# A change to a kernel

A Trainium2 kernel in raw Bass. Each change is traced through the code before it is run; then its result is given, and at the end why.

## The inputs

From the reference program:

~~~python
D_MODEL = 1024
BATCH = 1
SEQ = 1024
DEPTH = 1
MIX_WIDTH = D_MODEL
ATTN_WIDTH = MIX_WIDTH // 2
RET_WIDTH = MIX_WIDTH - ATTN_WIDTH
HEAD_DIM = 64
N_Q_HEADS = ATTN_WIDTH // HEAD_DIM
N_KV_HEADS = 2
GQA_GROUP = N_Q_HEADS // N_KV_HEADS
WINDOW = 128
BLOCK = 128
RET_HEADS = 4
RET_DK = RET_WIDTH // RET_HEADS
RET_DV = RET_WIDTH // RET_HEADS
CHUNK = 128
D_FF = 4 * D_MODEL
EPS = 1e-6
NEG_INF = -1e30
IN_SPLITS = (ATTN_WIDTH, N_KV_HEADS * HEAD_DIM, N_KV_HEADS * HEAD_DIM, RET_HEADS * RET_DK, RET_HEADS * RET_DK, RET_HEADS * RET_DV, RET_WIDTH)
IN_WIDTH = ATTN_WIDTH + 2 * N_KV_HEADS * HEAD_DIM + 2 * RET_HEADS * RET_DK + RET_HEADS * RET_DV + RET_WIDTH
kernel_name = 'hybrid_swa_sink_retention_adaln_block'
_drawn_inputs = setup_inputs
def setup_inputs(seed: int = 0) -> dict:
    key = jax.random.key(seed)
    ks = jax.random.split(key, 14)
    f32 = jnp.float32
    def normal(k, shape, scale):
        return jax.random.normal(k, shape, f32) * scale
    return {
        'x': normal(ks[0], (BATCH, SEQ, D_MODEL), 1.0),
        'c': normal(ks[1], (BATCH, D_MODEL), 1.0),
        'norm1_g': 1.0 + normal(ks[2], (DEPTH, D_MODEL), 0.05),
        'norm2_g': 1.0 + normal(ks[3], (DEPTH, D_MODEL), 0.05),
        'w_ada': normal(ks[4], (DEPTH, D_MODEL, 6 * D_MODEL), 0.5 * D_MODEL ** -0.5),
        'b_ada': normal(ks[5], (DEPTH, 6 * D_MODEL), 0.02),
        'w_in': normal(ks[6], (DEPTH, D_MODEL, IN_WIDTH), D_MODEL ** -0.5),
        'q_norm_g': 1.0 + normal(ks[7], (DEPTH, HEAD_DIM), 0.05),
        'k_norm_g': 1.0 + normal(ks[8], (DEPTH, HEAD_DIM), 0.05),
        'sinks': normal(ks[9], (DEPTH, N_Q_HEADS), 0.5),
        'ret_norm_g': 1.0 + normal(ks[10], (DEPTH, RET_WIDTH), 0.05),
        'w_out': normal(ks[11], (DEPTH, MIX_WIDTH, D_MODEL), MIX_WIDTH ** -0.5),
        'w_mlp1': normal(ks[12], (DEPTH, D_MODEL, D_FF), D_MODEL ** -0.5),
        'w_mlp2': normal(ks[13], (DEPTH, D_FF, D_MODEL), D_FF ** -0.5),
    }
def setup_inputs(seed=0):
    import zlib
    import numpy as np
    out = dict(_drawn_inputs(seed))
    spreads = {}
    factors = {'norm1_g': 3.787,
     'q_norm_g': 8.0,
     'k_norm_g': 8.0,
     'sinks': 200.0,
     'ret_norm_g': 7.364,
     'norm2_g': 8.0}
    for name, (base, spread) in spreads.items():
        noise = np.random.default_rng([zlib.crc32(name.encode()), seed]).standard_normal(out[name].shape)
        drawn = base * np.exp(spread * noise) if base else spread * noise
        out[name] = __import__('jax').numpy.asarray(drawn.astype(out[name].dtype))
    for name, factor in factors.items():
        out[name] = (out[name] * factor).astype(out[name].dtype)
    return out
~~~

## The kernel

This version passes the check below. Parts that the changes do not touch are left out, as marked.

~~~python
from contextlib import ExitStack
import concourse.bass as bass
from concourse import mybir
F32 = mybir.dt.float32
F32R = mybir.dt.float32r
ALU = mybir.AluOpType
ACT = mybir.ActivationFunctionType
AX_X = mybir.AxisListType.X
P = 128
D = 1024
S = 1024
KT = D // P
NB = S // P
HALF = 512
# ... lines 15 to 23 left out
N_OUT = D // P
XS = 4
HK = KT // 2
PAIRS = 16
CHUNK_PAIRS = 4
CHUNKS = PAIRS // CHUNK_PAIRS
# ... lines 30 to 34 left out
B11, B21, T2, T1, T3, B22, NT4 = range(7)
A11, A12, S2, S1, S3, S4, A22 = range(7)
# ... lines 37 to 56 left out
UP_SUMS = [("e25", 0), ("c22", 0), ("c11", 1), ("c11", 0), ("c12", 0), ("e25", 1), ("c22", 1), ("c21", 0), ("c12", 1),
           ("c21", 1), ("c11", 2)]
SQUARES = [("b22", 0), ("b11", 0), ("b12", 0), ("b21", 0), ("b22", 1), ("b11", 1), ("b12", 1)]
for _p in range(2, PAIRS):
    _more = _p + 1 < PAIRS
    UP_COPIES += [("e1", _p + 1)] * _more + [("e5", _p), ("e2", _p)]
    UP_SUMS += [("c11", _p + 1)] * _more + [("e25", _p), ("c22", _p), ("c12", _p), ("c21", _p)]
    SQUARES += [("b21", _p - 1)] + [("b11", 2)] * (_p == 2) + [("b11", _p + 1)] * _more + [("b22", _p), ("b12", _p)]
SQUARES += [("b21", PAIRS - 1)]
def count(table, name, p):
# ... lines 67 to 73 stand in the diff
C_W = 1552
V_C, V_BADA, V_N1, V_N2, V_RET, V_QG, V_KG, V_ROWS = 0, 8, 56, 64, 72, 76, 77, 78
def shape_constants():
    import numpy as np
    c = np.zeros((P, C_W), np.float64)
# ... lines 79 to 92 left out
def hybrid_layer(nc, x, c, norm1_g, norm2_g, w_ada, b_ada, w_in, q_norm_g, k_norm_g, sinks,
                 ret_norm_g, w_out, w_mlp1, w_mlp2, consts, x_spill, out):
    ctx = ExitStack()
    with ctx:
        KB = 1024
        BASE = 16512
        ACTS, REG, WTS, TMPB, TMP = BASE, BASE + 64 * KB, BASE + 160 * KB, BASE + 184 * KB, BASE + 200 * KB
        def at(name, shape, off, dt=F32):
            return nc.alloc_sbuf_tensor_at(name, [P] + shape, dt, offset=off)
        act_hi = at("act_hi", [KT, S], ACTS, F32R)
        act_lo = at("act_lo", [KT, S], ACTS + 32 * KB, F32R)
        proj = at("proj", [N_PROJ, S], REG + 8 * KB)
        x1t = at("x1t", [KT, S], REG)
        CMB = {B11: (ACTS, ACTS + 8 * KB), B22: (ACTS + 16 * KB, ACTS + 24 * KB), B21: (ACTS + 32 * KB, ACTS + 40 * KB),
               T3: (ACTS + 48 * KB, ACTS + 56 * KB), T1: (REG + 32 * KB, REG + 40 * KB), T2: (REG + 48 * KB, REG + 64 * KB),
               NT4: (REG + 56 * KB, REG + 72 * KB)}
        cmb_hi = [at(f"cmb_hi{i}", [HK, HALF], CMB[i][0], F32R) for i in range(7)]
        cmb_lo = [at(f"cmb_lo{i}", [HK, HALF], CMB[i][1], F32R) for i in range(7)]
        cmb_f = [at(f"cmb_f{i}", [HK, HALF], CMB[i][1]) for i in range(7)]
        wm_hi = at("wm_hi", [7 * HK, P], REG + 80 * KB, F32R)
        wm_lo = at("wm_lo", [7 * HK, P], WTS + 8 * KB, F32R)
        wm_f = at("wm_f", [7 * HK, P], WTS + 8 * KB)
        RAW = [[[WTS + (4 * o + 2 * l) * KB for l in range(2)] for o in range(2)],
# ... lines 116 to 121 stand in the diff
        w_lo = at("w_lo", [2, KT, P], WTS + 16 * KB, F32R)
        cst = at("cst", [C_W], TMP)
        small = {}
        o = TMP + C_W * 4
        for name, *shape in (("vec", V_ROWS), ("ct", KT), ("ada", 6 * KT), ("a1", KT), ("a2", KT), ("qg8", 1), ("eps", 1),
# ... lines 127 to 191 left out
        def sem(name):
            return ctx.enter_context(nc.semaphore(name))
# ... lines 194 to 205 left out
        s_evp, s_eva, s_evb, s_rel = (sem(n) for n in ("proj_stored", "out_a_added", "out_b_added", "relu_done"))
# ... lines 207 to 232 left out
        s_h2, s_f2, s_act2 = sem("normed2"), sem("normed2_shifted"), sem("normed2_split")
        s_tf, s_th, s_tl = sem("normed2_sums"), sem("normed2_sums_hi"), sem("normed2_sums_split")
        s_rawm = [sem("mlp_raw_loaded_0"), sem("mlp_raw_loaded_1")]
        s_s, s_whm, s_wlm = sem("weight_sums"), sem("mlp_weights_hi"), sem("mlp_weights_split")
# ... lines 237 to 242 stand in the diff
        out_t = out[0].rearrange("(b p) n -> p b n", p=P)
        block = ctx.enter_context(nc.Block())
        def wait(eng, s, v):
            if not isinstance(v, int) or v > 0:
                eng.wait_ge(s, v)
        def wait_used(eng, t):
            if t >= T_A:
                eng.wait_ge(s_mma, 3 if t == T_A else 2 * min(t - T_A + 1, N_OUT))
            elif t >= 0:
                eng.wait_ge(s_mmp, t + 1)
        def n_loads(t):
            return 2 if TQ <= t < TQ + GQA or T_A <= t < T_B else 1
        def loaded(t):
# ... lines 256 to 262 stand in the diff
            return 4 * (w - 1) + 2 * (i == A12)
        def blocks_of(i):
            return slice(HK * i, HK * (i + 1))
        def hi_of(w, i):
# ... lines 267 to 269 left out
        def slot_free(eng, w, i):
            if is_early(w, i):
                eng.wait_ge(s_mmb, N_OUT + early_tile(w, i) + 2)
            elif w:
# ... lines 274 to 290 left out
        def n_c11(p):
            return count(UP_SUMS, "c11", p)
# ... lines 293 to 298 left out
        def n_c21(p):
            return count(UP_SUMS, "c21", p)
        def n_b11(p):
            return count(SQUARES, "b11", p)
        def n_b22(p):
            return count(SQUARES, "b22", p)
        def n_b12(p):
            return count(SQUARES, "b12", p)
# ... lines 307 to 314 stand in the diff
                ("Z", False, 0, 1), ("X", False, 1, 0))
        ACC1 = 0
        NU = NB * NKV
        T_ATT = TQ + GQA
# ... lines 319 to 321 left out
        OUT_A = [(0, 0), (1, 0), (0, 1), (1, 1)] + [(m, half) for m in range(2, N_OUT) for half in range(2)]
        NORM2_UNITS = {N_OUT + 1: 1, N_OUT + 2: 1, N_OUT + 3: 1, N_OUT + 4: 1, N_OUT + 5: 1, N_OUT + 6: 1, N_OUT + 7: 2}
        assert sum(NORM2_UNITS.values()) == KT
        EARLY_HI = {4: [(0, A11), (0, A12)], 5: [(0, S1)], 6: [(0, S2)], 7: [(0, S4)], 8: [(0, S3), (0, A22)],
# ... lines 326 to 330 left out
        def _(sp):
            sp.dma_start(vrow[V_C:V_C + KT, :], c.rearrange("b (t p) -> (b t) p", p=P)).then_inc(s_c, 16)
            sp.dma_start(cst[:, 0:C_BLK], consts[:, 0:C_BLK]).then_inc(s_id, 16)
            for n in range(NB):
                if n >= XS:
                    sp.wait_ge(s_xtp, n - XS + 1)
                    sp.wait_ge(s_ssq, n - XS + 1)
                sp.dma_start(xin[:, n % XS, :], x[0, n * P:(n + 1) * P, :]).then_inc(s_xin[n], 16)
# ... lines 339 to 344 left out
            def load(slot, src, ks=KT):
                sp.dma_start(w_raw[:, slot, 0:ks, :], src).then_inc(s_raw[slot], 16)
            w_ada_k = w_ada[0].rearrange("(b p) n -> p b n", p=P)
            def load_rows(k):
                for j in range(2):
                    sp.dma_start(ada_rows[k][:, :, j, :], w_ada_k[:, :, j * D + k * P:j * D + (k + 1) * P]).then_inc(s_rows[k], 16)
# ... lines 351 to 363 left out
            for t in range(T_M):
                wait(sp, s_wlo, t - 1)
# ... lines 366 to 380 left out
                if t == 1:
                    for k in range(1, KT - 1):
                        load_rows(k)
                    sp.wait_ge(s_xtp, NB)
                    sp.wait_ge(s_ssq, NB)
                    load_rows(KT - 1)
                    sp.dma_start(cst[:, C_BLK:], consts[:, C_BLK:]).then_inc(s_cst, 16)
                if t == T_B + 2:
                    sp.wait_ge(s_mma, 2 * N_OUT)
                    sp.wait_ge(s_rt, NB)
                    sp.wait_ge(s_inn, NB)
                    sp.wait_ge(s_qd, NB - 1)
                    load_pair(0)
            sp.wait_ge(s_wlo, T_M)
            load_pair(1)
            def store(p, sem_done, dst, src):
                q, j = divmod(p, CHUNK_PAIRS)
                sp.dma_start(h_spill[q, dst, :, j, :].rearrange("i p n -> p i n"), stage[:, src, :]).then_inc(sem_done, 16)
            def store_b11(p):
                sp.wait_ge(s_sq, n_b11(p))
                store(p, s_stb11, slice(0, 1), slice(p % 2, p % 2 + 1))
            def store_b22(p):
                sp.wait_ge(s_sq, n_b22(p))
# ... lines 404 to 421 stand in the diff
                sp.wait_ge(s_wlm, SPLIT[p, A22])
                if p == 1:
                    sp.wait_ge(s_s, 4 * p + 4)
                load_pair(p + 2)
                if p == PAIRS - 1:
                    load_in_place(0, T3)
                    load_in_place(0, T2)
                if p:
                    store_sums(p - 1)
                    store_b21(p - 1)
                if p == 0:
                    store_b22(0)
# ... lines 434 to 446 stand in the diff
                        load_in_place(0, B21)
                    store_b22(p)
            for i in (B22, NT4):
                load_in_place(0, i)
            for w in range(PAIRS, 2 * PAIRS):
                q, pp = divmod(w - PAIRS, CHUNK_PAIRS)
                if w + 2 < 2 * PAIRS:
                    sp.wait_ge(s_wlm, SPLIT[w, A22])
                    load_pair(w + 2)
                if w == PAIRS + 1:
# ... lines 457 to 463 stand in the diff
                    load_combination(q + 1, B11, early[0])
                    load_combination(q + 1, B21, early[1])
                if pp == CHUNK_PAIRS - 1 and q + 1 < CHUNKS:
                    for i in (T2, T1, T3, B22, NT4):
                        load_in_place(q + 1, i)
            for i in range(4):
                sp.wait_ge(s_ost, KT - 1 + i)
                m, half = ((6, 0), (7, 1), (6, 1), (7, 0))[i]
                blocks = slice(half * NB // 2, (half + 1) * NB // 2)
                sp.dma_start(out_t[:, blocks, tokens(m)], ost[m][:, blocks, :]).then_inc(s_last, 16)
            sp.wait_ge(s_last, 64)
        @block.gpsimd
        def _(pool):
# ... lines 477 to 498 left out
            for u in range(4 * KT):
                load_ada2(u)
                if 2 <= u < KT + 2:
                    pool.dma_start(x_spill[u - 2], xt[:, u - 2, :]).then_inc(s_spill, 16)
            def back(m):
                pool.dma_start(x1t[:, m, :], x_spill[m]).then_inc(s_back[m], 16)
# ... lines 505 to 512 left out
            def q_decayed(n):
                wait(pool, s_o, n)
# ... lines 515 to 524 left out
            def weight_sum(w, i):
# ... lines 526 to 532 left out
                elif i == S2:
                    pool.wait_ge(s_s, 4 * w + sum_order(w).index(S1) + 1)
                    pool.tensor_tensor(out, s1, a11[:, :, :], ALU.subtract).then_inc(s_s, 1)
                elif i == S4:
                    pool.wait_ge(s_s, 4 * w + sum_order(w).index(S2) + 1)
                    pool.tensor_tensor(out, a12[:, :, :], s2, ALU.subtract).then_inc(s_s, 1)
                else:
                    pool.tensor_tensor(out, a11[:, :, :], a21[:, :, :], ALU.subtract).then_inc(s_s, 1)
# ... lines 541 to 562 left out
        def _(pe):
# ... lines 564 to 581 left out
            for n in range(NB):
                pe.wait_ge(s_xin[n], 16)
                wait(pe, s_xt, n - 1)
# ... lines 585 to 794 left out
            def x1_sums(half):
# ... lines 796 to 798 left out
                wait(pe, s_sd2, half)
# ... lines 800 to 803 left out
            def x1_spread(half):
                pe.wait_ge(s_diag2, half + 1)
                wait(pe, s_h2, half * KT)
                pe.matmul(ps[:, 6, :], ones[:, :], flat(diag2[:, :, :]), start=True, stop=True).then_inc(s_rinv2, 1)
            for b in range(2 * N_OUT):
# ... lines 809 to 811 left out
                if b < 2:
                    pe.wait_ge(s_eva, 2 * N_OUT - 1 + b)
                elif b < 4:
                    pe.wait_ge(s_kdn if b == 2 else s_rvn, NB)
                wait(pe, s_evb, b - 3)
# ... lines 817 to 848 left out
            def first_products(p):
                if p == 0:
                    pe.wait_ge(s_evb, 2 * N_OUT - 2)
# ... lines 852 to 858 left out
                if p == 0:
                    pe.wait_ge(s_evb, 2 * N_OUT)
                if p == AHEAD:
                    pe.wait_ge(s_cd, n_c12(0))
                elif p > AHEAD:
                    pe.wait_ge(s_cd, n_c11(p - 2))
                product(p, A12, up_bank(p, "W"), True, None if p else normed(2))
            def v_free(p):
                if p == 0:
                    pe.wait_ge(s_sd2, 2)
                elif p == 1:
                    pe.wait_ge(s_cd, n_c11(0))
                elif p == 2:
                    pe.wait_ge(s_cd, n_c21(0))
# ... lines 873 to 877 left out
            def y_free(p):
                if p == 0:
                    pe.wait_ge(s_h2, 2 * KT)
                elif p == 1:
                    pe.wait_ge(s_cd, n_c11(1))
                elif p == 2:
                    pe.wait_ge(s_cd, n_c12(1))
                else:
                    pe.wait_ge(s_cd, n_c21(p - 2))
            for p in range(AHEAD):
                first_products(p)
            for p in range(PAIRS):
                if AHEAD <= p + 1 < PAIRS:
                    first_products(p + 1)
                for i in up_order(p):
# ... lines 893 to 898 left out
                    elif i == S2:
                        pe.wait_ge(s_ec, n_e1(p))
                        product(p, S2, up_bank(p, "X"), False, None if p else normed_sums(4))
                    elif i == S4:
                        pe.wait_ge(s_ec, n_e5(p))
                        product(p, S4, up_bank(p, "V"), False, None if p else normed_sums(6))
                    else:
                        pe.wait_ge(s_cd, n_c22(p))
                        product(p, A22, up_bank(p, "Y"), False, None if p else normed_sums(8))
            def turn(m, half, bank):
                for n in range(NB // 2):
                    tr = pe.transpose(ps[:, bank, tokens(n)], x1t[:, m, tokens(half * NB // 2 + n)], ident)
# ... lines 911 to 917 stand in the diff
                d = w - PAIRS
                q, pp = divmod(d, CHUNK_PAIRS)
                e = 7 * d
                def added(n):
# ... lines 922 to 927 left out
                for i, (bank, first, _, _) in enumerate(DOWN):
                    if i in (S2, S3, S4, A22):
                        added(e + {S2: 1, S3: 3, S4: 4, A22: 5}[i])
                    if q == CHUNKS - 1 and pp:
                        if i in (S2, S4):
                            m = 2 * (pp - 1) + (i == S4)
                            added(e - (i == S2))
                            wait(pe, s_ost, m)
# ... lines 936 to 947 left out
        def _(act):
            def split_hi(t, slot, count):
                ks = k_tiles(t)
                act.wait_ge(s_raw[slot], count)
                if t >= T_B:
                    act.activation(wo_hi[:, t - T_B, :, :], w_raw[:, slot, 0:ks, :], ACT.Copy).then_inc(s_whi, 1)
                    return
                if t == 2:
                    act.wait_ge(s_adap, KT - 1)
                    act.activation(we_hi[:, 0, :, :], w_raw[:, 0, :, :], ACT.Copy).then_inc(s_whi, 1)
                    return
                wait_used(act, t - (4 if t == 4 else 2))
                act.activation(w_hi[:, slot, 0:ks, :], w_raw[:, slot, 0:ks, :], ACT.Copy).then_inc(s_whi, 1)
# ... lines 961 to 969 left out
            def rms_copy(half):
                act.wait_ge(s_rbp, half + 1)
                act.activation(rbc[:, HALVES[half]], ps[:, 6 + half, :], ACT.Copy).then_inc(s_rbc, 1)
            def ada_copy(k):
                act.wait_ge(s_adap, k + 1)
                wait(act, s_col, k - 1)
                act.activation(asb[:, k % 2, :], ps[:, 4 + k % 2, 0:2 * P], ACT.Copy).then_inc(s_asb, 1)
# ... lines 977 to 981 left out
            for n in range(NB):
                act.wait_ge(s_xin[n], 16)
                wait(act, s_ssq, n - 1)
# ... lines 985 to 991 left out
            act.activation(vec[:, :], ps[:, 5, 0:V_ROWS], ACT.Copy).then_inc(s_vec, 1)
# ... lines 993 to 1033 left out
            def probs_copy(n):
                b0 = 0 if n else 1
                act.wait_ge(s_pt, n + 1)
                wait(act, s_pv, n)
                act.activation(prt[:, b0:, :, :].rearrange("p b g n -> p (b g n)"),
                               ps[:, 4 + 2 * b0:8, :].rearrange("p b n -> p (b n)"), ACT.Copy).then_inc(s_pe, 1)
# ... lines 1040 to 1047 left out
            for t in range(N_PROJ):
# ... lines 1049 to 1072 left out
                act.activation(proj[:, t, :], bank_pair(t % 2), ACT.Silu if RG <= t < RV else ACT.Copy).then_inc(s_evp, 1)
                if t < T_ATT and t != TV:
                    squares(t)
            def ret_v(n):
                act.wait_ge(s_rt, n + 1)
                wait(act, s_o, n)
                wait(act, s_kv, n)
                act.activation(flat(rvn[:, :, :]), ps[:, 3, :], ACT.Copy).then_inc(s_rvn, 1)
            def ret_hi(n):
                act.wait_ge(s_rvl, n + 1)
                act.activation(act_hi[:, HK:, tokens(n)], rvl[:, :, :], ACT.Copy).then_inc(s_rhi, 1)
            def ret_norm(n):
# ... lines 1085 to 1087 left out
                wait(act, s_ot, n)
# ... lines 1089 to 1114 left out
            def weight_hi(w, i):
                out = hi_of(w, i)
                if i in (A11, A12, A22):
# ... lines 1118 to 1120 left out
                    act.activation(out, raw_of(w)[o][l][:, :, :], ACT.Copy).then_inc(s_whm, 1)
                else:
                    act.wait_ge(s_s, 4 * w + sum_order(w).index(i) + 1)
                    act.activation(out, wm_f[:, blocks_of(i), :], ACT.Copy).then_inc(s_whm, 1)
# ... lines 1125 to 1128 left out
            def norm2_first():
                k = unit[0]
                act.wait_ge(s_h2, unit[0] + 1)
                shifted(cmb_f[T2 if k < HK else NT4][:, k % HK, :])
                shifted(cmb_hi[B11 if k < HK else B21][:, k % HK, :]).then_inc(s_f2, 1)
                unit[0] += 1
            def norm2_second():
                k = unit[0] - KT
                act.wait_ge(s_h2, unit[0] + 1)
                if k < HK:
                    shifted(cmb_f[T3][:, k, :]).then_inc(s_f2, 1)
                else:
                    shifted(cmb_f[B22][:, k - HK, :])
                    shifted(cmb_hi[B22][:, k - HK, :]).then_inc(s_f2, 1)
                unit[0] += 1
            def sums_hi(n, i, part):
                act.wait_ge(s_tf, n)
                if i in (T2, NT4):
                    act.wait_ge(s_pd, PRODUCT[1 if i == T2 else 2, A12])
                h = halves_of(part)
                act.activation(cmb_hi[i][:, h, :], cmb_f[i][:, h, :], ACT.Copy).then_inc(s_th, 1)
            for b in range(2 * N_OUT):
# ... lines 1151 to 1157 left out
                act.wait_ge(s_evb, b + 1)
# ... lines 1159 to 1162 left out
                act.activation(sq2[:, b % 2, :], x1t[:, m, HALVES[half]], ACT.Square).then_inc(s_sq2, 1)
# ... lines 1164 to 1171 left out
            def e1(p):
                act.wait_ge(s_pd, PRODUCT[p, A11])
                if p == 0:
                    act.wait_ge(s_ss2, 2)
                if p >= 2:
                    act.wait_ge(s_tt, 4 * (p - 2) + 1)
                    act.wait_ge(s_stb11, 16 * p)
                act.activation(stage[:, p % 2, :], up_bank(p, "X"), ACT.Copy).then_inc(s_ec, 1)
            def e5(p):
                act.wait_ge(s_pd, PRODUCT[p, S1])
                if p:
                    act.wait_ge(s_tt, 4 * (p - 1) + 3)
                    act.wait_ge(s_stb22, 16 * p)
                act.activation(stage[:, ST_B22, :], up_bank(p, "V"), ACT.Copy).then_inc(s_ec, 1)
            def e2(p):
                act.wait_ge(s_cd, n_e25(p))
                if p:
# ... lines 1189 to 1194 stand in the diff
                act.wait_ge(s_pd, PRODUCT[PAIRS - 1 + CHUNK_PAIRS * q, i])
                for part in range(2):
                    act.activation(cmb_hi[i][:, halves_of(part), :], src[:, halves_of(part), :], ACT.Copy).then_inc(s_ch, 1)
            for _ in range(3):
                norm2_second()
            sums_hi(1, T1, 0)
# ... lines 1201 to 1203 left out
            sums_hi(2, T1, 1)
# ... lines 1205 to 1210 left out
            sums_hi(4, T2, 0)
            sums_hi(6, T2, 1)
            e5(0)
            sums_hi(7, NT4, 0)
            sums_hi(8, NT4, 1)
            e2(0)
            for p in range(PAIRS):
                if p >= 2:
                    weight_hi(p, A22)
                    if p == 2:
# ... lines 1221 to 1228 stand in the diff
                weight_hi(p + 1, S3)
                weight_hi(p + 1, S1)
                if p == 0:
# ... lines 1232 to 1243 stand in the diff
                    combination_hi(0, B21)
            def stage_out(m):
                act.wait_ge(s_ftr, 2 * m + 2)
                if m == 4:
                    act.wait_ge(s_wlm, SPLIT[2 * PAIRS - 1, A22])
                act.activation(ost[m][:, :, :].rearrange("p (h b) n -> p h (b n)", h=2),
                               ps[:, TURN_BANK:TURN_BANK + 2, :], ACT.Copy).then_inc(s_ost, 1)
            for w in range(PAIRS, 2 * PAIRS):
                q, pp = divmod(w - PAIRS, CHUNK_PAIRS)
                more, ends = w + 1 < 2 * PAIRS, pp == CHUNK_PAIRS - 1 and q + 1 < CHUNKS
                weight_hi(w, A22)
# ... lines 1255 to 1258 left out
                if pp == 0:
                    combination_hi(q, B22)
                if ends:
                    combination_hi(q + 1, B11)
                if more:
                    weight_hi(w + 1, A12)
                if pp == 0:
                    combination_hi(q, NT4)
                if ends:
                    combination_hi(q + 1, B21)
                if q == CHUNKS - 1 and pp:
# ... lines 1270 to 1278 stand in the diff
                if more:
                    weight_hi(w + 1, S2)
                if ends:
# ... lines 1282 to 1287 stand in the diff
                act.activation(flat(ost[m][:, half * NB // 2:(half + 1) * NB // 2, :]), ps[:, bank, :],
                               ACT.Copy).then_inc(s_ost, 1)
        @block.vector
        def _(dve):
# ... lines 1292 to 1296 left out
            def split_lo(t, slot):
                ks = k_tiles(t)
                dve.wait_ge(s_whi, t + 1)
                if t >= T_B:
                    m = t - T_B
                    dve.tensor_tensor(wo_lo[:, m, :, :], w_raw[:, slot, 0:ks, :], wo_hi[:, m, :, :].bitcast(F32),
                                      ALU.subtract).then_inc(s_wlo, 1)
                    return
                if t == 2:
                    dve.tensor_tensor(we_lo[:, 0, :, :], w_raw[:, 0, :, :], we_hi[:, 0, :, :].bitcast(F32),
                                      ALU.subtract).then_inc(s_wlo, 1)
                    return
                dve.tensor_tensor(w_lo[:, slot, 0:ks, :], w_raw[:, slot, 0:ks, :], w_hi[:, slot, 0:ks, :].bitcast(F32),
                                  ALU.subtract).then_inc(s_wlo, 1)
# ... lines 1311 to 1362 left out
            def scaled(k, half):
                if k == 0:
                    dve.wait_ge(s_rbc, half + 1)
                wait(dve, s_act1, 2 * (k - 2) + half + 1)
                dve.scalar_tensor_tensor(out=ht1[:, k % 2, HALVES[half]], in0=xt[:, k, HALVES[half]], scalar=a1[:, k:k + 1],
                                         in1=rbc[:, HALVES[half]], op0=ALU.mult, op1=ALU.mult).then_inc(s_t1, 1)
            def modulated_lo(k):
                for half in range(2):
                    dve.wait_ge(s_hi1, 2 * k + half + 1)
                    dve.scalar_tensor_tensor(out=act_lo[:, k, HALVES[half]], in0=ht1[:, k % 2, HALVES[half]],
                                             scalar=ada[:, k:k + 1], in1=act_hi[:, k, HALVES[half]].bitcast(F32),
                                             op0=ALU.add, op1=ALU.subtract).then_inc(s_act1, 1)
# ... lines 1375 to 1378 left out
            for k in range(KT):
                modulation(k)
                scaled(k, 0)
                if k == 0:
                    first_lo(0, slice(0, 1)).then_inc(s_wk, 1)
                scaled(k, 1)
                modulated_lo(k)
                if k == 0:
                    first_lo(1, slice(0, 1)).then_inc(s_wk, 1)
                    first_lo(0, slice(1, KT)).then_inc(s_wlo, 1)
                    first_lo(1, slice(1, KT)).then_inc(s_wlo, 1)
# ... lines 1390 to 1556 left out
            def weight_lo(w, i):
                dve.wait_ge(s_whm, SPLIT[w, i])
                if i in (A11, A12, A22):
                    o, l = ((0, 0), (0, 1), (1, 1))[(A11, A12, A22).index(i)]
                    src = raw_of(w)[o][l][:, :, :]
                else:
                    dve.wait_ge(s_s, 4 * w + sum_order(w).index({S1: S2, S2: S4}.get(i, i)) + 1)
                    src = wm_f[:, blocks_of(i), :]
                dve.tensor_tensor(lo_of(w, i), src, hi_of(w, i).bitcast(F32), ALU.subtract).then_inc(s_wlm, 1)
            unit = [0]
            def normed2():
# ... lines 1568 to 1571 left out
                wait(dve, s_f2, u - 1)
                dve.scalar_tensor_tensor(out=ht2[:, u % 2, :], in0=x1t[:, k, HALVES[half]], scalar=a2[:, k:k + 1],
                                         in1=ps[:, 6, :], op0=ALU.mult, op1=ALU.mult).then_inc(s_h2, 1)
                unit[0] += 1
            def norm2_diag(half):
                dve.wait_ge(s_sd2, half + 1)
                link(dve.reciprocal(rs2[:, half, :], sd2[:, half, :]))
                wait(dve, s_rinv2, half)
                dve.tensor_tensor(diag2[:, :, :], ident.unsqueeze(1).broadcast_to([P, HK, P]),
                                  rs2[:, half, :].unsqueeze(2).broadcast_to([P, HK, P]), ALU.mult).then_inc(s_diag2, 1)
            def norm2_lo(n):
                dve.wait_ge(s_f2, 2 * n + 2)
                i, h = (B11 if n < 2 else B21), halves_of(n % 2)
                dve.tensor_tensor(cmb_lo[i][:, h, :], cmb_f[T2 if n < 2 else NT4][:, h, :], cmb_hi[i][:, h, :].bitcast(F32),
                                  ALU.subtract).then_inc(s_act2, 1)
# ... lines 1587 to 1590 left out
            for b in range(2 * N_OUT):
# ... lines 1592 to 1595 left out
                dve.scalar_tensor_tensor(out=x1t[:, m, HALVES[half]], in0=ps[:, b % 4, :],
                                         scalar=ada[:, 2 * KT + m:2 * KT + m + 1], in1=x1t[:, m, HALVES[half]],
                                         op0=ALU.mult, op1=ALU.add).then_inc(s_evb, 1)
# ... lines 1599 to 1607 left out
            def sums_f(i, part):
                h = halves_of(part)
                t1, t2, t3, b22, nt4 = (cmb_f[c][:, h, :] for c in (T1, T2, T3, B22, NT4))
                if i == T1:
                    dve.wait_ge(s_f2, KT + 2 * part + 2)
                    dve.tensor_tensor(t1, t3, t2, ALU.subtract).then_inc(s_tf, 1)
                elif i == T3:
                    dve.wait_ge(s_f2, KT + HK + 2 * part + 2)
                    dve.tensor_tensor(t3, b22, t3, ALU.subtract).then_inc(s_tf, 1)
                elif i == T2:
                    dve.wait_ge(s_tf, 2 * part + 3)
                    dve.tensor_tensor(t2, t3, t2, ALU.add).then_inc(s_tf, 1)
                else:
                    dve.wait_ge(s_tf, 2 * part + 4)
                    dve.tensor_tensor(nt4, nt4, t2, ALU.subtract).then_inc(s_tf, 1)
            def sums_lo(n, i, part):
                wait(dve, s_th, n)
                h = halves_of(part)
                dve.tensor_tensor(cmb_lo[i][:, h, :], cmb_f[i][:, h, :], cmb_hi[i][:, h, :].bitcast(F32),
                                  ALU.subtract).then_inc(s_tl, 1)
            def c11(p):
                dve.wait_ge(s_pd, PRODUCT[p, A12])
                dve.wait_ge(s_ec, n_e1(p))
                dve.tensor_tensor(stage[:, p % 2, :], up_bank(p, "W"), stage[:, p % 2, :], ALU.add).then_inc(s_cd, 1)
            def e25(p):
                dve.wait_ge(s_pd, PRODUCT[p, S2])
                dve.wait_ge(s_ec, n_e5(p))
                dve.tensor_tensor(stage[:, ST_B22, :], up_bank(p, "X"), stage[:, ST_B22, :], ALU.add).then_inc(s_cd, 1)
            def c22(p):
                dve.wait_ge(s_cd, n_e25(p))
                dve.tensor_tensor(stage[:, ST_B22, :], up_bank(p, "Y"), stage[:, ST_B22, :], ALU.add).then_inc(s_cd, 1)
            def c12(p):
                dve.wait_ge(s_pd, PRODUCT[p, S4])
                dve.wait_ge(s_ec, n_e2(p))
                wait(dve, s_stt, 16 * p)
                dve.tensor_tensor(stage[:, ST_T3, :], up_bank(p, "V"), stage[:, ST_B21, :], ALU.add).then_inc(s_cd, 1)
            def c21(p):
                dve.wait_ge(s_pd, PRODUCT[p, A22])
                dve.tensor_tensor(stage[:, ST_B21, :], up_bank(p, "Y"), stage[:, ST_B21, :], ALU.add).then_inc(s_cd, 1)
            def squared(slot, done):
                dve.wait_ge(s_cd, done)
                dve.scalar_tensor_tensor(out=stage[:, slot, :], in0=stage[:, slot, :], scalar=0.0, in1=stage[:, slot, :],
                                         op0=ALU.max, op1=ALU.mult).then_inc(s_sq, 1)
# ... lines 1651 to 1656 stand in the diff
                dve.tensor_tensor(stage[:, ST_T2, :], b22, stage[:, ST_T1, :], ALU.subtract).then_inc(s_tt, 1)
            def last_sum(p):
                dve.wait_ge(s_sq, n_b21(p))
# ... lines 1660 to 1665 stand in the diff
                h = halves_of(part)
                dve.tensor_tensor(cmb_lo[i][:, h, :], src[:, h, :], cmb_hi[i][:, h, :].bitcast(F32),
                                  ALU.subtract).then_inc(s_clo, 1)
            def both_lo(q, i):
                combination_lo(q, i, 0)
                combination_lo(q, i, 1)
            norm2_diag(1)
            norm2_lo(HK - 1)
            weight_lo(2, A11)
# ... lines 1675 to 1709 left out
            squared(ST_B22, n_c22(0))
            squared(0, n_c11(0))
            weight_lo(1, S2)
            squared(ST_T3, n_c12(0))
            hidden_sums(0)
            weight_lo(1, S4)
            e25(1)
            c22(1)
            c21(0)
            squared(ST_B21, n_c21(0))
# ... lines 1720 to 1725 stand in the diff
            weight_lo(2, S1)
            c12(1)
            squared(ST_T3, n_c12(1))
            weight_lo(2, S2)
            c21(1)
            for p in range(2, PAIRS):
# ... lines 1732 to 1747 stand in the diff
                    squared(ST_B22, n_c22(p))
                    weight_lo(p + 1, S3)
# ... lines 1750 to 1761 stand in the diff
            def last_pair():
                p = PAIRS - 1
                squared(ST_B22, n_c22(p))
                yield
                c12(p)
                yield
                squared(ST_T3, n_c12(p))
                c21(p)
                yield
                hidden_sums(p)
                yield
# ... lines 1773 to 1781 stand in the diff
                                         scalar=ada[:, 5 * KT + m:5 * KT + m + 1], in1=x1t[:, m, HALVES[half]],
                                         op0=ALU.mult, op1=ALU.add).then_inc(s_evd, 1)
            remains = last_pair()
# ... lines 1785 to 1855 stand in the diff
_INS = ["x", "c", "norm1_g", "norm2_g", "w_ada", "b_ada", "w_in", "q_norm_g", "k_norm_g", "sinks", "ret_norm_g",
        "w_out", "w_mlp1", "w_mlp2"]
def kernel(**inputs):
    import numpy as np
# ... lines 1860 to 1869 left out
    args.append(nc.dram_tensor("x_spill", (KT, P, S), F32, kind="Internal").ap())
# ... lines 1871 to 1874 left out
~~~

## The check

Each version is built for the chip and then run in the instruction-level simulator with its race detector on. The run must end, and the outputs must be finite and agree with the reference within bounds. A version can fail by a data race, a semaphore race, a deadlock, NaN or inf, wrong values, a read of memory that it has not written, or a refusal by the build. The simulator fills memory that was never written with NaN and refuses most reads of bytes that still belong to an earlier tile.

## Change 1, to the kernel above

~~~diff
--- before.py
+++ after.py
@@ -67,7 +67,9 @@
     return table.index((name, p)) + 1
 def sum_order(w):
     return (S1, S2, S4, S3) if w == 0 else (S3, S1, S2, S4) if w == 1 else (S1, S3, S2, S4)
-STORED = (B11, B22, T1, T2, T3, B21, NT4)
+STORED = (B11, B22, T1, T3, B21, NT4)
+STORED_SPLIT = (T2,)
+PIECES = (B11, B21, T1, T3, B22, NT4)
 C_ID, C_BLK, C_DIST, C_DEC, C_QDEC, C_KDEC = 0, 128, 256, 512, 1024, 1536
 C_CHUNK = 1540
 C_SLOPE = 1544
@@ -116,6 +118,7 @@
                [[REG + 94 * KB, WTS + 22 * KB], [TMP + KB, TMP + 3 * KB]]]
         raw = [[[at(f"raw{b}{o}{l}", [HK, P], RAW[b][o][l]) for l in range(2)] for o in range(2)] for b in range(2)]
         stage = at("stage", [8, HALF], TMPB)
+        sums_high = at("sums_high", [len(STORED_SPLIT), HALF], REG + 28 * KB, F32R)
         early = [at(f"early{i}", [HK, HALF], TMPB + 8 * i * KB) for i in range(2)]
         w_raw = at("w_raw", [2, KT, P], WTS)
         w_hi = at("w_hi", [2, KT, P], WTS + 8 * KB, F32R)
@@ -237,6 +240,9 @@
         s_pd, s_ec, s_cd = sem("product_done"), sem("product_copied"), sem("up_sum_done")
         s_sq, s_tt = sem("squares_written"), sem("hidden_sums_written")
         s_stb11, s_stb22, s_stt, s_stb21 = (sem("b11_stored"), sem("b22_stored"), sem("hidden_sums_stored"), sem("b21_stored"))
+        s_hth, s_htl = sem("hidden_sums_hi"), sem("hidden_sums_lo")
+        s_sth, s_stl = sem("hidden_sums_hi_stored"), sem("hidden_sums_lo_stored")
+        s_x1out, s_x1in = sem("x1_tile_spilled"), sem("x1_tile_back")
         s_cl = [sem(f"combination_loaded_{i}") for i in range(7)]
         s_ch, s_clo, s_evd = sem("combination_hi"), sem("combination_split"), sem("down_product_added")
         s_ftr, s_ost = sem("final_transposed"), sem("out_staged")
@@ -256,7 +262,9 @@
             return 16 * sum(n_loads(v) for v in range(t % 2, t + 1, 2))
         def k_tiles(t):
             return HK if T_A <= t < T_M else KT
-        h_spill = nc.dram_tensor("h_spill", (CHUNKS, 7, P, CHUNK_PAIRS, HALF), F32, kind="Internal").ap()
+        h_spill = nc.dram_tensor("h_spill", (CHUNKS, len(STORED), P, CHUNK_PAIRS, HALF), F32, kind="Internal").ap()
+        split_spill = nc.dram_tensor("split_spill", (CHUNKS, 2, len(STORED_SPLIT), P, CHUNK_PAIRS, HALF), F32,
+                                     kind="Internal").ap()
         def is_early(w, i):
             return w in (1, 2) and i in (A11, A12)
         def early_tile(w, i):
@@ -307,8 +315,9 @@
         def n_b21(p):
             return count(SQUARES, "b21", p)
         ST_B22, ST_T1, ST_T2, ST_T3, ST_B21, ST_NT4 = 2, 3, 4, 5, 6, 7
+        SPLIT_SLOTS = slice(ST_T2 + 1 - len(STORED_SPLIT), ST_T2 + 1)
         def piece(q, i, part):
-            return 14 * q + 2 * i + part + 1
+            return 2 * len(PIECES) * q + 2 * PIECES.index(i) + part + 1
         def halves_of(part):
             return slice(2 * part, 2 * part + 2)
         DOWN = (("X", True, 0, 0), ("W", True, 0, 0), ("X", False, 0, 1), ("Z", True, 1, 1), ("X", False, 1, 1),
@@ -404,18 +413,33 @@
                 store(p, s_stb22, slice(1, 2), slice(ST_B22, ST_B22 + 1))
             def store_sums(p):
                 sp.wait_ge(s_tt, 4 * p + 3)
-                store(p, s_stt, slice(2, 5), slice(ST_T1, ST_T3 + 1))
+                store(p, s_stt, slice(2, 4), slice(ST_T1, ST_T3 + 1, 2))
             def store_b21(p):
                 sp.wait_ge(s_tt, 4 * p + 4)
-                store(p, s_stb21, slice(5, 7), slice(ST_B21, ST_NT4 + 1))
+                store(p, s_stb21, slice(len(STORED) - 2, len(STORED)), slice(ST_B21, ST_NT4 + 1))
+            def store_split(p):
+                q, j = divmod(p, CHUNK_PAIRS)
+                sp.wait_ge(s_hth, p + 1)
+                sp.dma_start(split_spill[q, 0, :, :, j, :].rearrange("i p n -> p i n"),
+                             sums_high[:, :, :].bitcast(F32)).then_inc(s_sth, 16)
+                sp.wait_ge(s_htl, p + 1)
+                sp.dma_start(split_spill[q, 1, :, :, j, :].rearrange("i p n -> p i n"),
+                             stage[:, SPLIT_SLOTS, :]).then_inc(s_stl, 16)
             def load_combination(q, i, dst):
                 sp.dma_start(dst[:, :, :], h_spill[q, STORED.index(i)]).then_inc(s_cl[i], 16)
             def load_in_place(q, i):
                 sp.wait_ge(s_pd, PRODUCT[PAIRS - 1 + CHUNK_PAIRS * q, i])
-                load_combination(q, i, cmb_f[i])
+                if i in STORED_SPLIT:
+                    n = STORED_SPLIT.index(i)
+                    sp.dma_start(cmb_hi[i][:, :, :].bitcast(F32), split_spill[q, 0, n]).then_inc(s_cl[i], 16)
+                    sp.dma_start(cmb_lo[i][:, :, :].bitcast(F32), split_spill[q, 1, n]).then_inc(s_cl[i], 16)
+                else:
+                    load_combination(q, i, cmb_f[i])
             def hidden_stored(q):
-                for s in (s_stb11, s_stb22, s_stt, s_stb21):
+                for s in (s_stb11, s_stb22, s_stt, s_stb21, s_sth, s_stl):
                     sp.wait_ge(s, 16 * CHUNK_PAIRS * (q + 1))
+            sp.wait_ge(s_evb, 2 * N_OUT)
+            sp.dma_start(x_spill[KT - 1], x1t[:, KT - 1, :]).then_inc(s_x1out, 16)
             for p in range(PAIRS):
                 if p == PAIRS - 1:
                     load_in_place(0, T1)
@@ -434,13 +458,17 @@
                     store_b11(0)
                     continue
                 if p == 1:
+                    store_split(0)
                     store_b22(1)
                     store_b11(1)
                     continue
                 if p == 2:
                     store_b11(2)
+                if p + 1 == PAIRS:
+                    store_split(p - 1)
                 if p + 1 < PAIRS:
                     store_b11(p + 1)
+                    store_split(p - 1)
                     if p == PAIRS - 2:
                         hidden_stored(0)
                         load_in_place(0, B11)
@@ -457,7 +485,11 @@
                     store_b22(PAIRS - 1)
                     store_sums(PAIRS - 1)
                     store_b21(PAIRS - 1)
-                if pp == 1 and q + 1 < CHUNKS:
+                if w == PAIRS + 2:
+                    store_split(PAIRS - 1)
+                    sp.wait_ge(s_sth, 16 * PAIRS)
+                    sp.dma_start(x1t[:, KT - 1, :], x_spill[KT - 1]).then_inc(s_x1in, 16)
+                if pp == (1 if q else 2) and q + 1 < CHUNKS:
                     hidden_stored(q + 1 if q else CHUNKS - 1)
                     if q:
                         sp.wait_ge(s_clo, piece(q, B21, 1))
@@ -911,7 +943,10 @@
                 tr.then_inc(s_ftr, 1)
             def hidden_there(q, i):
                 def wait_part(j):
-                    if j % 2 == 0:
+                    if i in STORED_SPLIT:
+                        if j == 0:
+                            pe.wait_ge(s_cl[i], 32 * (q + 1))
+                    elif j % 2 == 0:
                         pe.wait_ge(s_clo, piece(q, i, j // 2))
                 return wait_part
             for w in range(PAIRS, 2 * PAIRS):
@@ -1189,6 +1224,13 @@
                     act.wait_ge(s_tt, 4 * (p - 1) + 4)
                     act.wait_ge(s_stb21, 16 * p)
                 act.activation(stage[:, ST_B21, :], up_bank(p, "X"), ACT.Copy).then_inc(s_ec, 1)
+            def hidden_hi(p):
+                act.wait_ge(s_tt, 4 * p + 3)
+                if p == 0:
+                    act.wait_ge(s_h2, 2 * KT)
+                    act.wait_ge(s_x1out, 16)
+                wait(act, s_sth, 16 * p)
+                act.activation(sums_high[:, :, :], stage[:, SPLIT_SLOTS, :], ACT.Copy).then_inc(s_hth, 1)
             def combination_hi(q, i):
                 act.wait_ge(s_cl[i], 16 * (q + 1))
                 src = early[(B11, B21).index(i)] if q and i in (B11, B21) else cmb_f[i]
@@ -1221,8 +1263,11 @@
                         e1(2)
                     if p + 1 < PAIRS:
                         e1(p + 1)
+                        hidden_hi(p - 1)
                 if p:
                     e5(p)
+                if p == 1:
+                    hidden_hi(0)
                 if p and p + 1 < PAIRS:
                     weight_hi(p + 2, A11)
                     weight_hi(p + 2, A12)
@@ -1232,12 +1277,13 @@
                     weight_hi(1, A22)
                 elif p + 1 < PAIRS:
                     e2(p)
+                else:
+                    hidden_hi(p - 1)
+                if p == PAIRS - 1:
+                    combination_hi(0, T1)
                 weight_hi(p + 1, S2)
-                if p == PAIRS - 1:
-                    combination_hi(0, T2)
                 weight_hi(p + 1, S4)
                 if p == PAIRS - 1:
-                    combination_hi(0, T1)
                     e2(p)
                 if p == PAIRS - 2:
                     combination_hi(0, B11)
@@ -1270,9 +1316,6 @@
                     stage_out(2 * pp - 2)
                 if more:
                     weight_hi(w + 1, S3)
-                if ends:
-                    combination_hi(q + 1, T2)
-                if more:
                     weight_hi(w + 1, S1)
                 if q == CHUNKS - 1 and pp:
                     stage_out(2 * pp - 1)
@@ -1282,6 +1325,8 @@
                     combination_hi(q + 1, T1)
                 if more:
                     weight_hi(w + 1, S4)
+                if w == PAIRS + 1:
+                    hidden_hi(PAIRS - 1)
             for i, (m, half, bank) in enumerate(((6, 0, TURN_BANK), (7, 1, TURN_BANK + 1), (6, 1, LAST_BANK),
                                                   (7, 0, LAST_BANK + 1))):
                 act.wait_ge(s_ftr, 2 * (KT - 2) + i + 1)
@@ -1651,6 +1696,7 @@
             def hidden_sums(p):
                 b11, b12, b22 = stage[:, p % 2, :], stage[:, ST_T3, :], stage[:, ST_B22, :]
                 dve.wait_ge(s_sq, n_b12(p))
+                wait(dve, s_stl, 16 * p)
                 dve.tensor_tensor(stage[:, ST_T1, :], b12, b11, ALU.subtract).then_inc(s_tt, 1)
                 dve.tensor_tensor(stage[:, ST_T3, :], b22, b12, ALU.subtract).then_inc(s_tt, 1)
                 dve.wait_ge(s_tt, 4 * p + 1)
@@ -1660,6 +1706,11 @@
                 dve.wait_ge(s_tt, 4 * p + 3)
                 wait(dve, s_stb21, 16 * p)
                 dve.tensor_tensor(stage[:, ST_NT4, :], stage[:, ST_B21, :], stage[:, ST_T2, :], ALU.subtract).then_inc(s_tt, 1)
+            def hidden_lo(p):
+                dve.wait_ge(s_hth, p + 1)
+                dve.wait_ge(s_tt, 4 * p + 4)
+                dve.tensor_tensor(stage[:, SPLIT_SLOTS, :].bitcast(F32R), stage[:, SPLIT_SLOTS, :], sums_high[:, :, :].bitcast(F32),
+                                  ALU.subtract).then_inc(s_htl, 1)
             def combination_lo(q, i, part):
                 dve.wait_ge(s_ch, piece(q, i, part))
                 src = early[(B11, B21).index(i)] if q and i in (B11, B21) else cmb_f[i]
@@ -1720,6 +1771,7 @@
             last_sum(0)
             weight_lo(3, A11)
             weight_lo(3, A12)
+            hidden_lo(0)
             squared(ST_B22, n_c22(1))
             squared(1, n_c11(1))
             weight_lo(2, S3)
@@ -1732,16 +1784,19 @@
                 weight_lo(p, S4)
                 weight_lo(p, A22)
                 hidden_sums(p - 1)
+                squared(ST_B21, n_c21(p - 1))
+                last_sum(p - 1)
+                if p == 2:
+                    c11(2)
+                    squared(0, n_c11(2))
                 if p + 1 < PAIRS:
-                    squared(ST_B21, n_c21(p - 1))
-                    last_sum(p - 1)
-                    if p == 2:
-                        c11(2)
-                        squared(0, n_c11(2))
                     c11(p + 1)
                     squared((p + 1) % 2, n_c11(p + 1))
+                    hidden_lo(p - 1)
                     weight_lo(p + 2, A11)
                     weight_lo(p + 2, A12)
+                else:
+                    both_lo(0, B11)
                 e25(p)
                 c22(p)
                 if p + 1 < PAIRS:
@@ -1750,12 +1805,12 @@
                     c12(p)
                     squared(ST_T3, n_c12(p))
                 else:
-                    both_lo(0, B11)
-                    squared(ST_B21, n_c21(p - 1))
-                    last_sum(p - 1)
                     both_lo(0, B21)
                     weight_lo(p + 1, S3)
                 weight_lo(p + 1, S1)
+                if p + 1 == PAIRS:
+                    hidden_lo(p - 1)
+                    both_lo(0, T1)
                 weight_lo(p + 1, S2)
                 if p + 1 < PAIRS:
                     c21(p)
@@ -1773,9 +1828,13 @@
                 squared(ST_B21, n_c21(p))
                 last_sum(p)
                 yield
+                hidden_lo(p)
+                yield
             def add_product(w, i):
                 bank, _, o, half = DOWN[i]
                 m, e = 2 * ((w - PAIRS) % CHUNK_PAIRS) + o, 7 * (w - PAIRS) + i
+                if (w, i) == (PAIRS + CHUNK_PAIRS - 1, 0):
+                    dve.wait_ge(s_x1in, 16)
                 dve.wait_ge(s_pd, PRODUCT[w, i])
                 wait(dve, s_evd, e)
                 dve.scalar_tensor_tensor(out=x1t[:, m, HALVES[half]], in0=down_bank(w, bank),
@@ -1785,71 +1844,53 @@
             for w in range(PAIRS, 2 * PAIRS):
                 q, pp = divmod(w - PAIRS, CHUNK_PAIRS)
                 more, ends = w + 1 < 2 * PAIRS, pp == CHUNK_PAIRS - 1 and q + 1 < CHUNKS
-                if pp == 0:
-                    if w == PAIRS:
-                        add_product(w, 0)
-                        both_lo(0, T2)
-                        both_lo(0, T1)
-                    combination_lo(q, T3, 0)
-                    add_product(w, 1)
-                    add_product(w, 2)
-                    combination_lo(q, T3, 1)
-                    weight_lo(w, S4)
-                    combination_lo(q, B22, 0)
-                    add_product(w, 3)
-                    combination_lo(q, B22, 1)
-                    weight_lo(w, A22)
-                    add_product(w, 4)
-                    combination_lo(q, NT4, 0)
-                    combination_lo(q, NT4, 1)
-                    weight_lo(w + 1, A11)
-                    add_product(w, 5)
-                    weight_lo(w + 1, A12)
-                    weight_lo(w + 1, S3)
-                    weight_lo(w + 1, S1)
-                    add_product(w, 6)
-                    weight_lo(w + 1, S2)
-                    continue
                 weight_lo(w, S4)
                 weight_lo(w, A22)
+                if pp == 0:
+                    combination_lo(q, T3, 0)
                 add_product(w, 0)
-                if more:
+                if pp == 0:
+                    combination_lo(q, T3, 1)
+                elif more:
                     weight_lo(w + 1, A11)
                 add_product(w, 1)
-                if ends:
+                if pp == 0:
+                    weight_lo(w + 1, A11)
+                    combination_lo(q, B22, 0)
+                elif ends:
                     both_lo(q + 1, B11)
                 elif more:
                     weight_lo(w + 1, A12)
                 add_product(w, 2)
-                if ends:
+                if pp == 0:
+                    combination_lo(q, B22, 1)
+                    weight_lo(w + 1, A12)
+                elif ends:
                     weight_lo(w + 1, A12)
                     both_lo(q + 1, B21)
                 elif w == PAIRS + 1:
                     next(remains)
                 add_product(w, 3)
-                if w == PAIRS + 1:
+                if pp == 0:
+                    both_lo(q, NT4)
+                elif w == PAIRS + 1:
                     next(remains)
                 add_product(w, 4)
                 if w == PAIRS + 1:
                     next(remains)
                 if more:
                     weight_lo(w + 1, S3)
-                if ends:
-                    both_lo(q + 1, T2)
                 add_product(w, 5)
-                if ends:
-                    add_product(w, 6)
-                    weight_lo(w + 1, S1)
-                    weight_lo(w + 1, S2)
-                    add_product(w + 1, 0)
-                    both_lo(q + 1, T1)
-                    continue
                 if w == PAIRS + 1:
                     next(remains)
                 if more:
                     weight_lo(w + 1, S1)
+                if ends:
+                    both_lo(q + 1, T1)
                 add_product(w, 6)
                 if w == PAIRS + 1:
+                    next(remains)
+                if w == PAIRS + 2:
                     next(remains)
                 if more:
                     weight_lo(w + 1, S2)
~~~

### Trace

1. Hunks in order.
- Tables: `STORED` loses T2; `STORED_SPLIT = (T2,)` and `PIECES` are new.
- SBUF: `sums_high` [1,512] F32R at REG+28 KB. Six semaphores are new: s_hth, s_htl, s_sth, s_stl, s_x1out, s_x1in.
- DRAM: `h_spill` has six planes; `split_spill` is new.
- `SPLIT_SLOTS`, and `piece` with 12 pieces per chunk.
- SP: T1 and T3 store, `store_split`, T2 loaded as two halves, spill and return of x1t tile 7.
- PE: T2 waits for s_cl 32(q+1).
- ACT: `hidden_hi`, T2 conversions removed, T1 moved.
- DVE: wait on s_stl, `hidden_lo`, reordered last pair and down loop, a sixth generator stage.

2. Indices. `SPLIT_SLOTS` = slice(4,5), the slot ST_T2. `slice(ST_T1, ST_T3 + 1, 2)` gives slots 3 and 5, stored to planes 2:4, where T1 is index 2 and T3 index 3. B21 and NT4 go to planes 4:6. B11 and B22 remain planes 0 and 1. `load_combination` uses `STORED.index(i)`, which agrees. Source and target counts match.

3. Does `sums_high` destroy live data? x1t tiles take 4 KB each, so tile 7 is REG+28 to REG+32 KB and `sums_high` is its first 2 KB. SP waits s_evb 16 (all of x1t final), then stores tile 7. The first `hidden_hi(0)` waits `s_h2, 2 * KT` (the last normed2 read) and `s_x1out, 16`. ACT's own Square reads are earlier in its FIFO, and `e1(0)` already waits `s_ss2, 2`, which their sums feed. x_spill[7] was read by pool's `back(7)`, whose data the s_evb additions consume. The overwrite is safe.

4. The return of tile 7. At w=18 SP runs `store_split(15)` (waits s_hth 16, s_htl 16), waits s_sth 256, then loads x1t[7]. s_htl 16 proves DVE's last read of `sums_high`; s_sth 256 proves the DMA read. Tile 7 is added at pp=3, o=1, first in w=19; DVE waits `s_x1in, 16` at (19,0). w=16 to 18 touch tiles 0 to 5 only.

5. Reuse per pair. T2 slot: `hidden_sums(p)` writes it; `last_sum(p)` (s_tt 4p+4) and `hidden_hi(p)` (after 4p+3) read it. `hidden_lo(p)` overwrites after s_hth p+1 and s_tt 4p+4. The lo store follows s_htl, and `hidden_sums(p+1)` waits s_stl 16(p+1). May `hidden_hi(p+1)` overwrite `sums_high` while DVE reads it in `hidden_lo(p)`? It waits only s_sth 16(p+1) directly, but also s_tt 4(p+1)+3, which DVE reaches after s_stl 16(p+1), itself behind s_htl p+1. Ordered. `s_sth` and `s_stl` each have one DMA in flight.

6. T2's load: two DMAs share s_cl[2], reaching 32(q+1). The Trainium skill's DMA page warns that an intermediate count says nothing about which data landed; PE waits the full total, and the next two loads start after PRODUCT[19+4q', T2], so after PE consumed the old tile. Only both completions give 32. Good.

7. First trips for deadlock. DVE: `hidden_sums(0)`, weight_lo(1,S4), e25(1), c22(1), c21(0), last_sum(0), weight_lo(3,A11), (3,A12), `hidden_lo(0)`. ACT p=1: e5(1), hidden_hi(0) (s_tt 3), weight_hi(3,A11). e5(1) needs no later DVE work. SP p=1: load_pair(3), sums, b21, store_split(0), b22(1), b11(1). The loads precede the wait. DVE p=2 `hidden_sums(1)` waits s_stl 16: supplied.

8. Middle, p=7. DVE: hidden_sums(6) (s_stl 96, from store_split(5) in SP p=6), last_sum(6), c11(8), squared, hidden_lo(6). ACT: e1(8) (s_tt 25, s_stb11 128), then hidden_hi(6). SP: sums(6), b21(6), b11(8), split(6), b22(7). SP's b11(8) needs DVE's square, which precedes hidden_lo(6). No cycle.

9. Last pair. DVE p=15: hidden_sums(14), last_sum(14), both_lo B11, e25, c22, both_lo B21, S3, S1, hidden_lo(14), both_lo T1, S2. ACT: e5(15), S3, S1, hidden_hi(14), T1, S2, S4, e2(15). T1's load needs only PRODUCT[15,S1] and is first on SP. e5(15) needs s_stb22 240, stored in SP p=14. e2(15) needs s_stb21 240, from b21(14), behind SP's wait on PRODUCT[15,S2], which needs e1 only. It clears.

10. Piece order. ACT: B11, B21 (p=14), T1 (p=15), then T3, B22, NT4 in w=16; at chunk ends B11, B21, T1. DVE has the same order. `PIECES` = (B11,B21,T1,T3,B22,NT4) matches. The T3 conversion in ACT is in omitted lines, but it sat ahead of B22 in the old numbering as well. The weight order S4, A22, A11, A12, S3, S1, S2 is unchanged on DVE in every branch, so SPLIT counts hold.

11. Down loop cycles. w=19: both_lo(1,T1) precedes add 6. ACT's T1 follows weight_hi(20,S2), needing products of w=19 up to S3, which need at most `added(e+3)`; DVE has done adds 0 to 5. NT4's load needs PRODUCT[19,A22], behind added(e+5). All available.

12. Generator: six stages. w=17 takes five (after adds 2, 3, 4, 5, 6), w=18 the sixth, `hidden_lo(15)`. ACT's hidden_hi(15) at the end of w=17 waits s_tt 63, set by stage four. SP w=17 stores the rest, w=18 the split. `early` covers the stage bytes; its load follows `hidden_stored(3)` with s_sth and s_stl 256, so stage is free. load_pair(20) is issued before that stall.

13. Legality. The DMAs use `.bitcast(F32)` on their F32R tiles, so both sides are F32 and there is no cast on a hardware queue, which the skill's DMA page restricts to GpSimd. The hi comes from an F32R Copy and the lo from an F32R output, so the loaded bits are rounded already. Whether the builder objects to a matmul operand last written by such a DMA is not printed, and the Trainium skill does not say.

14. Forecast: a pass. The riskiest access is `sums_high` over x1t tile 7, closed by `act.wait_ge(s_x1out, 16)`, `s_h2` at 16 and `dve.wait_ge(s_x1in, 16)`. The residue is the omitted lines and the DMA-written F32R operand.

Verdict before the run: it passes the check (chance of passing: 77 in 100).

### Result

The version passed the check. It also gave the right result on a Trainium2 chip.

## Why change 1 passed

A near version read memory that it had not written, or went out of bounds:

~~~text
RuntimeError: Attempt to read data for sbuf tensor stage_85 (id: 42) accessed memory that's potentially conflicting with
  - stage_low_86 (line 103, 
~~~

From that version to this one:

~~~diff
--- before.py
+++ after.py
@@ -119,5 +119,4 @@
         raw = [[[at(f"raw{b}{o}{l}", [HK, P], RAW[b][o][l]) for l in range(2)] for o in range(2)] for b in range(2)]
         stage = at("stage", [8, HALF], TMPB)
-        stage_low = at("stage_low", [8, HALF], TMPB, F32R)
         sums_high = at("sums_high", [len(STORED_SPLIT), HALF], REG + 28 * KB, F32R)
         early = [at(f"early{i}", [HK, HALF], TMPB + 8 * i * KB) for i in range(2)]
@@ -455,6 +454,4 @@
                     store_sums(p - 1)
                     store_b21(p - 1)
-                    if p > 1:
-                        store_split(p - 1)
                 if p == 0:
                     store_b22(0)
@@ -468,6 +465,9 @@
                 if p == 2:
                     store_b11(2)
+                if p + 1 == PAIRS:
+                    store_split(p - 1)
                 if p + 1 < PAIRS:
                     store_b11(p + 1)
+                    store_split(p - 1)
                     if p == PAIRS - 2:
                         hidden_stored(0)
@@ -490,6 +490,6 @@
                     sp.wait_ge(s_sth, 16 * PAIRS)
                     sp.dma_start(x1t[:, KT - 1, :], x_spill[KT - 1]).then_inc(s_x1in, 16)
-                if pp == 1 and q + 1 < CHUNKS:
-                    hidden_stored(q + 1)
+                if pp == (1 if q else 2) and q + 1 < CHUNKS:
+                    hidden_stored(q + 1 if q else CHUNKS - 1)
                     if q:
                         sp.wait_ge(s_clo, piece(q, B21, 1))
@@ -1710,5 +1710,5 @@
                 dve.wait_ge(s_hth, p + 1)
                 dve.wait_ge(s_tt, 4 * p + 4)
-                dve.tensor_tensor(stage_low[:, SPLIT_SLOTS, :], stage[:, SPLIT_SLOTS, :], sums_high[:, :, :].bitcast(F32),
+                dve.tensor_tensor(stage[:, SPLIT_SLOTS, :].bitcast(F32R), stage[:, SPLIT_SLOTS, :], sums_high[:, :, :].bitcast(F32),
                                   ALU.subtract).then_inc(s_htl, 1)
             def combination_lo(q, i, part):
~~~

The easiest break was the in-place low half. `hidden_lo` subtracts `sums_high` from the T2 slot and must leave an F32R result there. `store_split` then reads it as `stage[:, SPLIT_SLOTS, :]`, and `last_sum` reads the same T2 slot of `stage` before `hidden_lo` overwrites it.

The near version wrote it through `stage_low`, a second tensor of the same [8, HALF] shape at the same `TMPB` offset. Its run stopped on a read of `stage_85` that conflicts with `stage_low_86`. The message names the tensors, not the reading instruction; the likely reader is the low-half DMA in `store_split`. The rule comes from the message and the stated check: in most reads, bytes last written under one allocated tensor may not be read through another.

This version deletes `stage_low` and writes `stage[:, SPLIT_SLOTS, :].bitcast(F32R)`, so the dtype changes but the tensor does not. Order is kept by `s_htl` before the store and `wait(dve, s_stl, 16 * p)` before the next sums.

The other new alias, `sums_high` over x1t tile 7, is always written under its own name before it is read. The tile is spilled first (`s_x1out`) and reloaded under the name `x1t` before its next add (`s_x1in`).

The trace in hindsight. Steps 3 to 6 and 12 carried the pass. Step 13 looked at the F32R output only as a dtype and did not ask under which tensor name the low half is written and then read, which is where the near version failed.

Step 9 is incomplete. `b21(14)` does stand behind SP's wait on `PRODUCT[15, S2]`, but SP first runs `load_in_place(0, T3)`, which waits on `PRODUCT[15, S3]`, and the step leaves that wait out. Its "needs e1 only" names only the wait printed beside the S2 product, and PE must also get through the products it issues earlier. The conclusion survived.

Step 10 leaned on left-out lines for the T3 conversion. The result settles the doubt in step 13 for this kernel: the build accepts the T2 matmul operand written by a DMA from `split_spill` through `bitcast(F32)`.

To carry over. When a change reinterprets the dtype of a buffer in place, check that the write and every later read go through the same allocated tensor, here with a bitcast, since this checker rejects most reads through a tensor other than the one that last wrote the bytes.
